# A change to a kernel

A Trainium2 kernel in raw Bass for eight cores. Each change is traced through the code before it is run; then its result is given, and at the end why.

## The inputs

From the reference program:

~~~python
D_MODEL = 1024
BATCH = 8
SEQ = 2048
DEPTH = 1
ATTN_HEADS = 8
QK_NOPE_DIM = 64
QK_ROPE_DIM = 32
QK_HEAD_DIM = QK_NOPE_DIM + QK_ROPE_DIM
V_HEAD_DIM = 64
Q_LORA_RANK = D_MODEL // 4
KV_LORA_RANK = D_MODEL // 8
ROPE_THETA = 10000.0
Q_BLOCK = 128
ATTN_WIDTH = ATTN_HEADS * V_HEAD_DIM
SSM_HEADS = 8
SSM_HEAD_DIM = 64
SSM_INNER = SSM_HEADS * SSM_HEAD_DIM
SSM_GROUPS = 2
SSM_STATE = 128
SSM_CONV = 5
SSM_CHUNK = 128
SSM_CONV_CH = SSM_INNER + 2 * SSM_GROUPS * SSM_STATE
D_MIX = ATTN_WIDTH + SSM_INNER
D_FF = 4 * D_MODEL
EPS = 1e-6
IN_SPLITS = (Q_LORA_RANK, KV_LORA_RANK, QK_ROPE_DIM, SSM_INNER, SSM_CONV_CH, 2 * SSM_HEADS)
IN_WIDTH = Q_LORA_RANK + KV_LORA_RANK + QK_ROPE_DIM + SSM_INNER + SSM_CONV_CH + 2 * SSM_HEADS
def setup_inputs(seed: int = 0) -> dict:
    key = jax.random.key(seed)
    ks = jax.random.split(key, 24)
    f32 = jnp.float32
    def nrm(k, shape, fan_in):
        return jax.random.normal(k, shape, f32) * (fan_in ** -0.5)
    def gain(k, shape):
        return 1.0 + 0.02 * jax.random.normal(k, shape, f32)
    x = jax.random.normal(ks[0], (BATCH, SEQ, D_MODEL), f32)
    positions = (jnp.arange(SEQ, dtype=jnp.int32)[None, :]
                 + jax.random.randint(ks[1], (BATCH, 1), 0, 4096, dtype=jnp.int32))
    a_log_fwd = jnp.log(jax.random.uniform(ks[13], (DEPTH, SSM_HEADS), f32, 1.0, 16.0))
    a_log_bwd = jnp.log(jax.random.uniform(ks[14], (DEPTH, SSM_HEADS), f32, 1.0, 16.0))
    def dt_bias(k):
        dt = jnp.exp(jax.random.uniform(k, (DEPTH, SSM_HEADS), f32, np.log(1e-3), np.log(1e-1)))
        return dt + jnp.log(-jnp.expm1(-dt))
    return {
        'x': x,
        'positions': positions,
        'ln_mix_g': gain(ks[2], (DEPTH, D_MODEL)),
        'w_in': nrm(ks[3], (DEPTH, D_MODEL, IN_WIDTH), D_MODEL),
        'q_a_norm_g': gain(ks[4], (DEPTH, Q_LORA_RANK)),
        'w_uq': nrm(ks[5], (DEPTH, Q_LORA_RANK, ATTN_HEADS * QK_HEAD_DIM), Q_LORA_RANK),
        'kv_a_norm_g': gain(ks[6], (DEPTH, KV_LORA_RANK)),
        'w_ukv': nrm(ks[7], (DEPTH, KV_LORA_RANK, ATTN_HEADS * (QK_NOPE_DIM + V_HEAD_DIM)), KV_LORA_RANK),
        'q_norm_g': gain(ks[8], (DEPTH, QK_HEAD_DIM)),
        'k_norm_g': gain(ks[9], (DEPTH, QK_HEAD_DIM)),
        'attn_out_norm_g': gain(ks[10], (DEPTH, ATTN_WIDTH)),
        'conv_w': nrm(ks[11], (DEPTH, SSM_CONV, 1, SSM_CONV_CH), SSM_CONV),
        'conv_b': 0.02 * jax.random.normal(ks[12], (DEPTH, SSM_CONV_CH), f32),
        'a_log_fwd': a_log_fwd,
        'a_log_bwd': a_log_bwd,
        'dt_bias_fwd': dt_bias(ks[15]),
        'dt_bias_bwd': dt_bias(ks[16]),
        'd_skip': gain(ks[17], (DEPTH, SSM_HEADS)),
        'ssm_norm_g': gain(ks[18], (DEPTH, SSM_INNER)),
        'w_out': nrm(ks[19], (DEPTH, D_MIX, D_MODEL), D_MIX),
        'ln_mlp_g': gain(ks[20], (DEPTH, D_MODEL)),
        'w_mlp_up': nrm(ks[21], (DEPTH, D_MODEL, D_FF), D_MODEL),
        'w_mlp_down': nrm(ks[22], (DEPTH, D_FF, D_MODEL), D_FF),
    }
~~~

## The kernel

This version passes the check below. Parts that the changes do not touch are left out, as marked.

~~~python
import math
from contextlib import ExitStack
import numpy as np
import concourse.bass as bass
import concourse.mybir as mybir
from concourse.bass_utils import run_bass_kernel_spmd
F32 = mybir.dt.float32
BF16 = mybir.dt.bfloat16
I32 = mybir.dt.int32
AF = mybir.ActivationFunctionType
ALU = mybir.AluOpType
AX = mybir.AxisListType
S = 2048
D = 1024
NT = 16
EPS = 1e-6
IN_W = 1968
C_LNMIX, C_LNMLP, C_QA, C_KVA, C_GK, C_GQ, C_GATT, C_GSSM, C_CONVB, C_CONVW, NCOL = 0, 8, 16, 18, 19, 20, 21, 29, 33, 41, 81
B_DTB, B_ALOG, B_DSKIP, B_GQR, B_GKR, B_INVF, NBC = 0, 16, 32, 40, 72, 104, 120
NEG = -30000.0
MAGIC = 12582912.0
TWO_PI = 2.0 * math.pi
C1 = 6.28125
C2 = TWO_PI - C1
def build_nc():
    nc = bass.Bass("TRN2", target_bir_lowering=False)
    x_d = nc.dram_tensor("x", [S, D], F32, kind="ExternalInput").ap()
    pos_d = nc.dram_tensor("pos", [128, NT], I32, kind="ExternalInput").ap()
    pcol_d = nc.dram_tensor("pcol", [128, NCOL], F32, kind="ExternalInput").ap()
    pbc_d = nc.dram_tensor("pbc", [128, NBC], F32, kind="ExternalInput").ap()
    cb_d = nc.dram_tensor("cb", [2, D], F32, kind="ExternalInput").ap()
    w_in_d = nc.dram_tensor("w_in", [D, IN_W], F32, kind="ExternalInput").ap()
    w_uq_d = nc.dram_tensor("w_uq", [256, 768], F32, kind="ExternalInput").ap()
    w_ukv_d = nc.dram_tensor("w_ukv", [128, 1024], F32, kind="ExternalInput").ap()
    w_out_d = nc.dram_tensor("w_out", [D, D], F32, kind="ExternalInput").ap()
    w_up_d = nc.dram_tensor("w_up", [D, 4096], F32, kind="ExternalInput").ap()
    w_dn_d = nc.dram_tensor("w_dn", [4096, D], F32, kind="ExternalInput").ap()
    out_d = nc.dram_tensor("out", [S, D], F32, kind="ExternalOutput").ap()
    T, A, V, G, Y = nc.tensor, nc.scalar, nc.vector, nc.gpsimd, nc.sync
    with ExitStack() as es:
        sem = lambda name: es.enter_context(nc.semaphore(name))
        sb = lambda name, shape, dt=F32: es.enter_context(nc.sbuf_tensor("s_" + name, shape, dt))
        s_a, s_v, s_g = sem("a_own"), sem("v_own"), sem("g_own")
        own = {"a": 0, "v": 0, "g": 0}
        def a_then(ins):
            own["a"] += 1
            ins.then_inc(s_a, 1)
            A.wait_ge(s_a, own["a"])
        def v_then(ins):
            own["v"] += 1
            ins.then_inc(s_v, 1)
            V.wait_ge(s_v, own["v"])
        def g_then(ins):
            own["g"] += 1
            ins.then_inc(s_g, 1)
            G.wait_ge(s_g, own["g"])
        def bc(ap, n, axis, shape):
            return ap.unsqueeze(axis).to_broadcast(shape)
# ... lines 59 to 61 left out
        ident_b = sb("ident_b", [128, 128], BF16)
# ... lines 63 to 65 left out
        QT = sb("QT", [128, 4, 8, 512], BF16)
        hT = sb("hT", [128, 8, S], BF16)
        BIG = sb("BIG", [128, 2, NT, 512])
        BIGb = BIG[:].bitcast(BF16)
        KT = BIGb[0:96, 1].rearrange("p a b -> p (a b)").rearrange("p (h s) -> p h s", s=S)
# ... lines 71 to 73 left out
        Y.dma_start(out=pcol[:], in_=pcol_d).then_inc(d_par, 16)
        Y.dma_start(out=pbc[:], in_=pbc_d).then_inc(d_par, 16)
        Y.dma_start(out=posi[:], in_=pos_d).then_inc(d_par, 16)
        PAR = 48
        g_then(G.memset(ident_f, 1.0))
        g_then(G.affine_select(out=ident_f, in_=ident_f, pattern=[[1, 128]], compare_op=ALU.is_equal,
                               fill=0.0, base=0, channel_multiplier=-1))
# ... lines 81 to 84 left out
        CONST = 4
        def tk(t):
            return slice(t * 128, (t + 1) * 128)
        def xs(c):
            return BIGb[:, 0, c, 0:512]
        def bct(i, c):
            return BIGb[:, 0, c, 512 + i * 128:512 + (i + 1) * 128]
        def zact(c):
            return BIGb[:, 1, c, 0:512]
        def prevb(c):
            return BIGb[:, 1, c, 512:1024]
        def b_tm(g, c):
            return QT[:, 2 + c // 8, 4 + c % 8 // 2, c % 2 * 256 + g * 128:c % 2 * 256 + (g + 1) * 128]
# ... lines 98 to 100 left out
        with ExitStack() as ph:
            sbp = lambda name, shape, dt=F32: ph.enter_context(nc.sbuf_tensor("s_" + name, shape, dt, side="right"))
            Vt = sbp("Vt", [128, NT, 8, 65], BF16)
            wB = sbp("wB", [128, 8, 1040], BF16)
            with ExitStack() as ph2:
                sb2 = lambda name, shape, dt=F32: ph2.enter_context(nc.sbuf_tensor("s_" + name, shape, dt))
                ps2 = lambda name, shape, dt=F32: ph2.enter_context(nc.psum_tensor("p_" + name, shape, dt))
# ... lines 108 to 153 left out
                def sp1():
                    for t in range(NT):
                        if t >= 3:
                            Y.wait_ge(g_xn, t - 2)
                        Y.dma_start(out=xt[t % 3][:], in_=x_d[tk(t), :]).then_inc(d_x[t % 3], 16)
                def pool_set():
                    for dc in range(8):
                        G.dma_start(out=wA[:, dc, :], in_=w_in_d[dc * 128:(dc + 1) * 128, 0:416]).then_inc(d_wA, 16)
                    G.dma_start(out=wuq[:], in_=w_uq_d.rearrange("(c p) n -> p c n", p=128)).then_inc(d_wq, 16)
                    G.dma_start(out=wukv[:], in_=w_ukv_d).then_inc(d_wq, 16)
# ... lines 164 to 176 left out
                def dve_wq():
                    V.wait_ge(d_wq, 32)
                    V.tensor_tensor(wuq[:], wuq[:], bc(pcol[:, C_QA:C_QA + 2], 768, 2, [128, 2, 768]), ALU.mult).then_inc(v_wq, 1)
                    V.tensor_scalar(wukv[:], wukv[:], pcol[:, C_KVA:C_KVA + 1], None, ALU.mult).then_inc(v_wq, 1)
# ... lines 181 to 362 left out
                def pool1():
# ... lines 364 to 373 left out
                    for step in range(NT + 7):
# ... lines 375 to 414 left out
                        if 0 <= t < NT:
                            S_ = st[:, t, :]
# ... lines 417 to 431 left out
            sbS = lambda name, shape, dt=F32: phS.enter_context(nc.sbuf_tensor("s_" + name, shape, dt))
# ... lines 433 to 436 left out
            PREP = sbS("PREP", [128, 4, 256])
            TAB = sbS("TAB", [128, 3232])
# ... lines 439 to 454 left out
            with ExitStack() as ph3:
                sb3 = lambda name, shape, dt=F32: ph3.enter_context(nc.sbuf_tensor("s_" + name, shape, dt, side="right"))
                ps3 = lambda name, shape, dt=F32: ph3.enter_context(nc.psum_tensor("p_" + name, shape, dt))
                NPL, NPT = 3, 6
# ... lines 459 to 463 left out
                PT = [sb3(f"PT{i}", [128, 512], BF16) for i in range(NPT)]
# ... lines 465 to 480 left out
                N_IT = 4 * 8 * NT
                STEPS = N_IT + 32
                CC = (4, 5, 6, 7, 0, 1, 2, 3)
                OFF = 16
                PACE = [("D", t, 0, 0) for t in range(NT)]
# ... lines 486 to 489 left out
                def conv_ps(i, j):
                    return psX if i == 7 and j % 2 == 1 else psC
                PR = 484
                def beside(step):
                    return PACE[step - OFF] if 0 <= step - OFF < len(PACE) else ("", 0, 0, 0)
                def at(step, first, every, n):
                    k, r = divmod(step - first, every)
                    return k if r == 0 and 0 <= k < n else None
                def split(i):
                    return i // 128, i // 16 % 8, i % 16
# ... lines 500 to 623 left out
                def dve_conv():
                    V.tensor_scalar(cw2[:].rearrange("p k c -> p (k c)"), pcol[:, C_CONVW:C_CONVW + 40], 0.5, None, ALU.mult).then_inc(v_brow, 1)
                    V.wait_ge(d_cb, 16)
                    v_then(V.tensor_scalar(brow[:], cbr, 0.5, None, ALU.mult))
                    V.wait_ge(g_m2, 1)
                    v_then(V.tensor_scalar(cbh, brow[:], m2[:, 0:1], None, ALU.mult))
                    V.scalar_tensor_tensor(brow[:], cbr, 0.5, cbh, ALU.mult, ALU.subtract).then_inc(v_brow, 1)
                def sp2():
                    Y.wait_ge(v_QT, NT)
                    Y.wait_ge(a_KT, NT)
                    Y.dma_start(out=cbr, in_=cb_d).then_inc(d_cb, 16)
# ... lines 635 to 734 left out
                def pool2():
# ... lines 736 to 754 left out
                    g_then(G.tensor_tensor(ident3[:], ident_b[:, 0:32], ident_b[:, 32:64], ALU.add))
                    G.tensor_tensor(ident3[:], ident3[:], ident_b[:, 64:96], ALU.add).then_inc(g_set, 1)
                    for qc in range(4):
                        G.wait_ge(v_ssa, qc + 1)
# ... lines 759 to 774 left out
        wo = phO.enter_context(nc.sbuf_tensor("s_wo", [128, 8, D], BF16, side="right"))
        t1 = sbS("t1", [128, 2, 512])
        ss6 = sbS("ss6", [128, NT])
        rl = [t1[:].rearrange("p a b -> p (a b)").bitcast(BF16)[:, 512 * i:512 * (i + 1)] for i in range(2)]
        NFG = 8
        U_N = 12
        d_wo, v_wo = sem("d_wo"), sem("v_wo")
        d_wup, d_wdn = [sem("d_wup0"), sem("d_wup1")], [sem("d_wdn0"), sem("d_wdn1")]
        a_hT6, p_u, a_rl, g_act, p_dn, v_acc, d_out = sem("a_hT6"), sem("p_u"), sem("a_rl"), sem("g_act"), sem("p_dn"), sem("v_acc"), sem("d_out")
        with ExitStack() as ps_all:
            psn = lambda name, shape, dt=F32: ps_all.enter_context(nc.psum_tensor("p_" + name, shape, dt))
            ps_z = [psn(f"ps_z{i}", [128, 512]) for i in range(2)]
            ps_y = psn("ps_y", [128, 512])
            ps_yo = psn("ps_yo", [128, 512])
            ps_st = psn("ps_st", [128, 512])
# ... lines 790 to 793 left out
            def wup0(dc):
                return QT[:, dc // 4, 4 + dc % 4, :]
            def wdn0(fc, half):
                return QT[:, 2 + fc // 2, 4 + fc % 2 * 2 + half, :]
            def actT(fc, tb):
                return QT[:, tb, fc, :]
            def load_wup0(fg):
                for a in range(2):
                    G.dma_start(out=QT[:, a, 4:8, :], in_=w_up_d[a * 512:(a + 1) * 512, fg * 512:(fg + 1) * 512].rearrange("(c p) f -> p c f", p=128)).then_inc(d_wup[0], 16)
            def load_wdn0(fg):
                for a in range(2):
                    G.dma_start(out=QT[:, 2 + a, 4:8, :].rearrange("p (c h) n -> p c (h n)", h=2),
                                in_=w_dn_d[fg * 512 + a * 256:fg * 512 + (a + 1) * 256, :].rearrange("(c p) n -> p c n", p=128)).then_inc(d_wdn[0], 16)
            def gains_up(fg):
                sl = fg % 2
                V.wait_ge(d_wup[sl], (32, 16)[sl] * (fg // 2 + 1))
                for dc in range(8):
                    w = wup0(dc) if sl == 0 else wup1[:, dc, :]
                    V.tensor_scalar(w, w, pcol[:, C_LNMLP + dc:C_LNMLP + dc + 1], None, ALU.mult).then_inc(v_gup, 1)
            def relu(iu):
                A.wait_ge(p_u, iu + 1)
                if iu >= 2:
                    A.wait_ge(g_act, iu - 1)
                A.activation(rl[iu % 2], psU[iu % 4][:], AF.Relu).then_inc(a_rl, 1)
            def square(iu):
                G.wait_ge(a_rl, iu + 1)
                if iu >= 16:
                    G.wait_ge(p_dn, 32 * (iu // 16 - 1) + 8 * (iu // 4 % 4 + 1))
                G.tensor_tensor(actT(iu % 4, iu // 4 % 4), rl[iu % 2], rl[iu % 2], ALU.mult).then_inc(g_act, 1)
            with ExitStack() as ph5:
                sb5 = lambda name, shape, dt=F32: ph5.enter_context(nc.sbuf_tensor("s_" + name, shape, dt))
# ... lines 825 to 838 left out
                xn6 = [TABb[:, 2080 + 1024 * i:3104 + 1024 * i] for i in range(2)]
                h8 = lambda ap: ap.rearrange("p (h d) -> p h d", d=64)
                p_t4, a_tr, p_z, a_z, p_cb, a_cb = sem("p_t4"), sem("a_tr"), sem("p_z"), sem("a_z"), sem("p_cb"), sem("a_cb")
                g_xw, p_st, v_sm, v_st, a_pv = sem("g_xw"), sem("p_st"), sem("v_sm"), sem("v_st"), sem("a_pv")
                p_zz, a_e = [sem("p_zzf"), sem("p_zzb")], [sem("a_ef"), sem("a_eb")]
                v_M, g_xd, p_y, p_yo, v_t1, g_ts, v_u = [sem("v_M0"), sem("v_M1")], sem("g_xd"), sem("p_y"), sem("p_yo"), sem("v_t1"), sem("g_ts"), sem("v_u")
                g_yg, a_sq5, g_r5, a_yn, p_tr, a_mx = sem("g_yg"), sem("a_sq5"), sem("g_r5"), sem("a_yn"), sem("p_tr"), sem("a_mx")
                d_x6, p_o, v_xa = [sem("d_x6_0"), sem("d_x6_1")], [sem("p_o0"), sem("p_o1")], [sem("v_xa0"), sem("v_xa1")]
                a_xs, g_xn6, p_t6, v_e6, v_r6, v_gup = sem("a_xs"), sem("g_xn6"), sem("p_t6"), sem("v_e6"), sem("v_r6"), sem("v_gup")
                NB = NT - 1
                def pool_xw(n):
                    d_, c = (1, NT - 1 - n) if n < NB else (0, n - NB)
                    if n >= 2:
                        G.wait_ge(p_st, n - 1)
                    G.tensor_tensor(h8(xsw[n % 2][:]), h8(xs(c)), bc(wsb[:, d_, c, :], 64, 2, [128, 8, 64]), ALU.mult).then_inc(g_xw, 1)
                def pe_st(n):
                    c = NT - 1 - n if n < NB else n - NB
                    ps = ps_yo if n < NB and n % 2 == 1 else ps_st
                    T.wait_ge(g_xw, n + 1)
                    if n < NB and n >= 2:
                        T.wait_ge(v_st, n - 1)
                    if n >= NB:
                        T.wait_ge(v_st, n)
                    for g in range(2):
                        ins = T.matmul(ps[:, g * 256:(g + 1) * 256], lhsT=b_tm(g, c), rhs=xsw[n % 2][:, g * 256:(g + 1) * 256], start=True, stop=True)
                    ins.then_inc(p_st, 1)
                def dve_sm(n):
                    d_, c = (1, NT - 1 - n) if n < NB else (0, n - NB)
                    if n == 0 or n == NB:
                        return
                    V.wait_ge(v_st, n)
                    if n >= 2:
                        V.wait_ge(a_pv, n - 1)
                    V.tensor_tensor(h8(state[n % 2][:]), h8(state[(n - 1) % 2][:]), bc(cdec[:, d_, c, :], 64, 2, [128, 8, 64]), ALU.mult).then_inc(v_sm, 1)
                def dve_sa(n):
                    ps = ps_yo if n < NB and n % 2 == 1 else ps_st
                    V.wait_ge(p_st, n + 1)
                    if n == 0 or n == NB:
                        if n > 0:
                            V.wait_ge(a_pv, n - 1)
                        V.tensor_copy(state[n % 2][:], ps[:]).then_inc(v_st, 1)
                    else:
                        V.wait_ge(v_sm, n if n < NB else n - 1)
                        V.tensor_tensor(state[n % 2][:], state[n % 2][:], ps[:], ALU.add).then_inc(v_st, 1)
                def act_pv(n):
                    A.wait_ge(v_st, n + 1)
                    if n < NB:
                        A.copy(prevb(NT - 2 - n), state[n % 2][:]).then_inc(a_pv, 1)
                    else:
                        c = n - NB
                        if c >= 2:
                            A.wait_ge(p_yo, 2 * c)
                        A.copy(prevf[c % 2], state[n % 2][:]).then_inc(a_pv, 1)
                def pe_t4(n):
                    half, g = 1 - n // 2, n % 2
                    if n >= 2:
                        T.wait_ge(a_tr, n - 1)
                    for k in range(8):
                        ins = T.transpose(ps_z[n % 2][:].bitcast(BF16)[:, tk(k)], bct(g, 8 * half + k), ident_b[:])
                    ins.then_inc(p_t4, 1)
                def act_t4(n):
                    half, g = 1 - n // 2, n % 2
                    A.wait_ge(p_t4, n + 1)
                    A.copy(QT[:, 2 + half, 4:8, :].rearrange("p j (e k) -> p (j e) k", k=256)[:, :, g * 128:(g + 1) * 128],
                           ps_z[n % 2][:].bitcast(BF16).rearrange("p (t k) -> p t k", k=128)).then_inc(a_tr, 1)
                def pe_z(t):
                    if t >= 2:
                        T.wait_ge(a_z, t - 1)
                    for dc in range(8):
                        ins = T.matmul(ps_o6[t % 2][:], lhsT=hT[:, dc, tk(t)], rhs=QT[:, dc // 4, 4 + dc % 4, :], start=dc == 0, stop=dc == 7)
                    ins.then_inc(p_z, 1)
                def act_z(t):
                    A.wait_ge(p_z, t + 1)
                    A.activation(zact(t), ps_o6[t % 2][:], AF.Silu).then_inc(a_z, 1)
                def pe_cb(n):
                    q, g = divmod(n, 2)
                    T.wait_ge(a_tr, 4) if n < 2 else T.wait_ge(a_cb, n - 1)
                    for k in range(4):
                        ins = T.matmul(ps_z[g][:, tk(k)], lhsT=bct(g, 4 * q + k), rhs=bct(2 + g, 4 * q + k), start=True, stop=True)
                    ins.then_inc(p_cb, 1)
                def act_cb(n):
                    q, g = divmod(n, 2)
                    A.wait_ge(p_cb, n + 1)
                    A.wait_ge(p_z, 4 * q + 4)
                    A.copy(hT[:, g, q * 512:(q + 1) * 512], ps_z[g][:]).then_inc(a_cb, 1)
                ZST = 6
                def sp5():
                    Y.wait_ge(v_mixE, 8)
                    for t in range(NT):
                        if t >= 2:
                            Y.wait_ge(v_xa[0], t - 1)
                            Y.wait_ge(v_xa[1], t - 1)
                        Y.dma_start(out=xt6[t % 2][:], in_=x_d[tk(t), :]).then_inc(d_x6[t % 2], 16)
                def pe4():
                    T.wait_ge(a_E, N_IT)
                    T.wait_ge(v_si, 32)
                    T.wait_ge(g_wz, 8)
                    pe_t4(0)
                    pe_t4(1)
# ... lines 938 to 953 left out
                    def Z(d_, g, c):
                        if not 0 <= c < NT:
                            return
                        if c == 0 and g == 0:
                            T.wait_ge(a_cb, 8)
                            T.wait_ge(g_set, 5)
                        else:
                            T.wait_ge(a_e[d_], 2 * c + g)
                        zz, b, r = ps_z[d_], d_ * 4 + c // 4, c % 4 * 8 + g * 4
                        z3 = zz[:].rearrange("p (h l) -> p h l", l=128)
                        T.matmul(z3, lhsT=ident_b[:], rhs=bc(nmask[:, d_, :], 4, 1, [128, 4, 128]), start=True, stop=False, skip_group_check=True)
                        T.matmul(z3, lhsT=neguT3[:, b, :], rhs=bc(ident3[0:96, r:r + 4], 128, 2, [96, 4, 128]), start=False, stop=False, skip_group_check=True)
                        for hl in range(4):
                            ins = T.matmul(zz[:, tk(hl)], lhsT=ident3[0:96, r + hl:r + hl + 1].to_broadcast([96, 128]), rhs=acsT3[:, b, :],
                                           start=False, stop=hl == 3, skip_group_check=True)
                        ins.then_inc(p_zz[d_], 1)
                    def O(half, t):
                        if not 0 <= t < NT:
                            return
                        T.wait_ge(a_mx, t + 1)
                        if t == 0:
                            T.wait_ge(a_z, NT)
                            T.wait_ge(v_wo, 4)
                            T.wait_ge(v_mixE, 8)
                        else:
                            T.wait_ge(v_xa[half], t)
                        cs = slice(half * 512, (half + 1) * 512)
                        for j in range(4):
                            T.matmul(ps_o6[half][:], lhsT=QT[:, t // 4, j, tk(t % 4)], rhs=wo[:, j, cs], start=j == 0, stop=False)
                        for j in range(4):
                            ins = T.matmul(ps_o6[half][:], lhsT=mixs[t % 4][:, j, :], rhs=wo[:, 4 + j, cs], start=False, stop=j == 3)
                        ins.then_inc(p_o[half], 1)
                    def TR(c):
                        if not 0 <= c < NT:
                            return
                        T.wait_ge(a_yn, c + 1)
                        if c > 0:
                            T.wait_ge(a_mx, c)
                        if c > 2:
                            T.wait_ge(a_hT6, c - 2)
                        for j in range(4):
                            ins = T.transpose(ps_tr[:, tk(j)], ynb[c % 2][:, tk(j)], ident_b[:])
                        ins.then_inc(p_tr, 1)
                    def T6(t):
                        if not 0 <= t < NT:
                            return
                        T.wait_ge(g_xn6, t + 1)
                        T.wait_ge(a_mx, min(t + 3, NT))
                        if t > 0:
                            T.wait_ge(a_hT6, t)
                        for dc in range(8):
                            ins = T.transpose(ps_tr[:, tk(dc)], xn6[t % 2][:, tk(dc)], ident_b[:])
                        ins.then_inc(p_t6, 1)
                    def YO(g, c):
                        if not 0 <= c < NT:
                            return
                        if c == 0 and g == 0:
                            T.wait_ge(v_st, NB)
                            T.wait_ge(a_pv, NB)
                        if 2 * c + g > 0:
                            T.wait_ge(v_t1, 2 * c + g)
                        if c > 0:
                            T.wait_ge(a_pv, NB + c)
                        for d_ in range(2):
                            if (c, d_) in ((0, 0), (NT - 1, 1)):
                                continue
                            prev = prevf[(c - 1) % 2] if d_ == 0 else prevb(c)
                            ins = T.matmul(ps_yo[:, d_ * 256:(d_ + 1) * 256], lhsT=bct(2 + g, c), rhs=prev[:, g * 256:(g + 1) * 256], start=True, stop=True)
                        ins.then_inc(p_yo, 1)
                    def Y_(g, c):
                        if not 0 <= c < NT:
                            return
                        T.wait_ge(v_M[g], c + 1)
                        T.wait_ge(g_xd, c + 1)
                        if g == 0 and c > 0:
                            T.wait_ge(v_u, c)
                        T.matmul(ps_y[:, g * 256:(g + 1) * 256], lhsT=ident_b[:], rhs=xsd[c % 2][:, g * 256:(g + 1) * 256], start=True, stop=False, skip_group_check=True)
                        for hl in range(4):
                            h = g * 4 + hl
                            for d_ in range(2):
                                ins = T.matmul(ps_y[:, h * 64:(h + 1) * 64], lhsT=Mt[g][:, d_ * 4 + hl, :], rhs=xs(c)[:, h * 64:(h + 1) * 64], start=False,
                                               stop=hl == 3 and d_ == 1, skip_group_check=True)
                        ins.then_inc(p_y, 1)
                    def U(iu):
                        tb, fc = divmod(iu, 4)
                        if iu == 0:
                            T.wait_ge(a_e[0], 2 * NT)
                            T.wait_ge(v_gup, 8)
                        if iu == 1:
                            T.wait_ge(a_e[1], 2 * NT)
                        if iu == 2:
                            T.wait_ge(v_t1, 2 * NT)
                        if iu == 3:
                            T.wait_ge(v_u, NT)
                        if iu >= 4:
                            T.wait_ge(a_rl, iu - 3)
                        T.wait_ge(a_hT6, 4 * tb + 4)
                        for dc in range(8):
                            ins = T.matmul(psU[iu % 4][:], lhsT=wup0(dc)[:, tk(fc)], rhs=hT[:, dc, tb * 512:(tb + 1) * 512], start=dc == 0, stop=dc == 7)
                        ins.then_inc(p_u, 1)
                    for s in range(NT + 7):
                        Z(0, 0, s)
                        Z(1, 0, s)
                        O(0, s - 4)
                        YO(0, s - 1)
                        Z(0, 1, s)
                        Y_(0, s - 1)
                        TR(s - 3)
                        if 0 <= s - 1 < NB:
                            pe_st(NB + s - 1)
                        YO(1, s - 1)
                        Z(1, 1, s)
                        O(1, s - 4)
                        T6(s - 5)
                        Y_(1, s - 1)
                        if 0 <= s - NT - 1 < U_N // 2:
                            U(2 * (s - NT - 1))
                            U(2 * (s - NT - 1) + 1)
                    for iu in range(U_N, 16):
                        U(iu)
                def act4():
# ... lines 1075 to 1089 left out
                    def E(d_, g, c):
                        if not 0 <= c < NT:
                            return
                        A.wait_ge(p_zz[d_], 2 * c + g + 1)
                        if c > 0:
                            A.wait_ge(v_M[g], c)
                        A.activation(Et[g][:, d_ * 4:d_ * 4 + 4, :].rearrange("p h l -> p (h l)"), ps_z[d_][:], AF.Exp).then_inc(a_e[d_], 1)
                    def SQ(c):
                        if not 0 <= c < NT:
                            return
                        A.wait_ge(g_yg, c + 1)
                        if c >= 2:
                            A.wait_ge(p_tr, c - 1)
                        for g in range(2):
                            cs = slice(g * 256, (g + 1) * 256)
                            ins = A.activation(ynb[c % 2][:, cs], yg[c % 2][:, cs], AF.Square, scale=1.0 / 16, accum_out=ss5[:, c, g:g + 1])
                        ins.then_inc(a_sq5, 1)
                    def YN(c):
                        if not 0 <= c < NT:
                            return
                        A.wait_ge(g_r5, c + 1)
                        for g in range(2):
                            cs = slice(g * 256, (g + 1) * 256)
                            ins = A.mul(ynb[c % 2][:, cs], yg[c % 2][:, cs], ss5[:, c, 2 + g:3 + g])
                        ins.then_inc(a_yn, 1)
                    def MX(c):
                        if not 0 <= c < NT:
                            return
                        A.wait_ge(p_tr, c + 1)
                        if c >= 4:
                            A.wait_ge(p_o[0], c - 3)
                            A.wait_ge(p_o[1], c - 3)
                        A.copy(mixs[c % 4][:].rearrange("p j k -> p (j k)"), ps_tr[:, 0:512]).then_inc(a_mx, 1)
                    def XS(t):
                        if not 0 <= t < NT:
                            return
                        A.wait_ge(v_xa[0], t + 1)
                        A.wait_ge(v_xa[1], t + 1)
                        if t == 0:
                            A.wait_ge(p_yo, 2 * NT)
                        else:
                            A.wait_ge(a_xs, t)
                        A.activation(sq6, BIG[:, :, t, :], AF.Square, scale=D ** -0.5, accum_out=ss6[:, t:t + 1]).then_inc(a_xs, 1)
                    def HE(t):
                        if not 0 <= t < NT:
                            return
                        A.wait_ge(p_t6, t + 1)
                        A.copy(hT[:, :, tk(t)], ps_tr[:].rearrange("p (c k) -> p c k", k=128)).then_inc(a_hT6, 1)
                    for s in range(NT + 7):
                        E(0, 0, s)
                        if 0 <= s - 2 < NB:
                            act_pv(NB + s - 2)
                        E(1, 0, s)
                        YN(s - 3)
                        E(0, 1, s)
                        MX(s - 3)
                        E(1, 1, s)
                        SQ(s - 2)
                        HE(s - 5)
                        if s == NT + 1:
                            A.wait_ge(g_ts, NT)
                        if 0 <= s - NT - 1 < U_N // 2:
                            relu(2 * (s - NT - 1))
                            XS(3 * (s - NT - 1))
                            XS(3 * (s - NT - 1) + 1)
# ... lines 1155 to 1158 left out
                def dve4():
# ... lines 1160 to 1168 left out
                    def M(g, c):
                        if not 0 <= c < NT:
                            return
                        V.wait_ge(a_e[0], 2 * c + g + 1)
                        V.wait_ge(a_e[1], 2 * c + g + 1)
                        if c > 0:
                            V.wait_ge(p_y, 2 * c - 1 + g)
                        V.tensor_tensor(Mt[g][:], Et[g][:], bc(hT[:, g, tk(c)], 8, 1, [128, 8, 128]), ALU.mult).then_inc(v_M[g], 1)
                    def T1(g, c):
                        if not 0 <= c < NT:
                            return
                        V.wait_ge(p_yo, 2 * c + g + 1)
                        if g == 0 and c > 0:
                            V.wait_ge(g_ts, c)
                        lo, hi = (1, 2) if c == 0 else (0, 1) if c == NT - 1 else (0, 2)
                        V.tensor_tensor(t1[:, lo:hi, g * 256:(g + 1) * 256].rearrange("p d (h k) -> p d h k", k=64),
                                        ps_yo[:].rearrange("p (d h k) -> p d h k", d=2, k=64)[:, lo:hi],
                                        bc(eacs[:, lo:hi, c, g * 4:g * 4 + 4], 64, 3, [128, hi - lo, 4, 64]), ALU.mult).then_inc(v_t1, 1)
                    def U(c):
                        if not 0 <= c < NT:
                            return
                        V.wait_ge(g_ts, c + 1)
                        V.wait_ge(p_y, 2 * c + 2)
                        if c >= 2:
                            V.wait_ge(a_yn, c - 1)
                        V.tensor_tensor(yg[c % 2][:], t1s[:], ps_y[:], ALU.add).then_inc(v_u, 1)
                    def XA(half, t):
                        if not 0 <= t < NT:
                            return
                        cs = slice(half * 512, (half + 1) * 512)
                        V.wait_ge(d_x6[t % 2], 16 * (t // 2 + 1))
                        V.wait_ge(p_o[half], t + 1)
                        V.tensor_tensor(BIG[:, half, t, :], xt6[t % 2][:, cs], ps_o6[half][:], ALU.add).then_inc(v_xa[half], 1)
                    for s in range(NT + 7):
# ... lines 1203 to 1213 left out
                        if s == 4:
                            gains_up(0)
                    V.wait_ge(a_xs, NT)
                    V.tensor_scalar(ss6[:], ss6[:], EPS, None, ALU.add).then_inc(v_e6, 1)
                    V.wait_ge(v_e6, 1)
                    V.reciprocal(ss6[:], ss6[:]).then_inc(v_r6, 1)
                def pool4():
                    G.wait_ge(v_mixE, 8)
# ... lines 1222 to 1228 left out
                    def YG(c):
                        if not 0 <= c < NT:
                            return
                        G.wait_ge(v_u, c + 1)
                        if c == 0:
                            G.wait_ge(a_z, NT)
                        G.tensor_tensor(yg[c % 2][:], yg[c % 2][:], zact(c), ALU.mult).then_inc(g_yg, 1)
                    def R5(c):
                        if not 0 <= c < NT:
                            return
                        G.wait_ge(a_sq5, c + 1)
                        g_then(G.tensor_scalar(ss5[:, c, 2:4], ss5[:, c, 0:2], EPS, None, ALU.add))
                        G.tensor_tensor(ss5[:, c, 2:4], ss5[:, c, 2:4], mhalf[:, 0:2], ALU.pow).then_inc(g_r5, 1)
                    def PX(t):
                        if not 0 <= t < NT:
                            return
                        G.wait_ge(v_xa[0], t + 1)
                        G.wait_ge(v_xa[1], t + 1)
                        if t >= 2:
                            G.wait_ge(p_t6, t - 1)
                        G.tensor_copy(xn6[t % 2].rearrange("p (a b) -> p a b", b=512), BIG[:, :, t, :]).then_inc(g_xn6, 1)
                    def TS(c):
                        if not 0 <= c < NT:
                            return
                        G.wait_ge(v_t1, 2 * c + 2)
                        if c > 0:
                            G.wait_ge(v_u, c)
                        if c == 0:
                            G.tensor_copy(t1s[:], t1[:, 1]).then_inc(g_ts, 1)
                        elif c == NT - 1:
                            G.tensor_copy(t1s[:], t1[:, 0]).then_inc(g_ts, 1)
                        else:
                            G.tensor_tensor(t1s[:], t1[:, 0], t1[:, 1], ALU.add).then_inc(g_ts, 1)
                    def XD(c):
                        if not 0 <= c < NT:
                            return
                        if c >= 2:
                            G.wait_ge(p_y, 2 * c - 2)
                        G.tensor_tensor(h8(xsd[c % 2]), h8(xs(c)), bc(pbc[:, B_DSKIP:B_DSKIP + 8], 64, 2, [128, 8, 64]), ALU.mult).then_inc(g_xd, 1)
# ... lines 1268 to 1291 left out
            with ExitStack() as ph7:
                sb7 = lambda name, shape, dt=F32: ph7.enter_context(nc.sbuf_tensor("s_" + name, shape, dt))
                wup1 = sb7("wup1", [128, 8, 512], BF16)
                wdn1 = sb7("wdn1", [128, 4, D], BF16)
                wup = [wup0, lambda dc: wup1[:, dc, :]]
                wdn = [wdn0, lambda fc, half: wdn1[:, fc, half * 512:(half + 1) * 512]]
                def pool6():
                    G.wait_ge(a_hT6, NT)
                    for fg in range(NFG):
                        if fg + 1 < NFG:
                            sl = (fg + 1) % 2
                            if fg > 0:
                                G.wait_ge(p_u, 16 * fg)
                            if sl == 0:
                                load_wup0(fg + 1)
                            else:
                                G.dma_start(out=wup1[:], in_=w_up_d[:, (fg + 1) * 512:(fg + 2) * 512].rearrange("(c p) f -> p c f", p=128)).then_inc(d_wup[1], 16)
                            if fg > 0:
                                G.wait_ge(p_dn, 32 * fg)
                            if sl == 0:
                                load_wdn0(fg + 1)
                            else:
                                G.dma_start(out=wdn1[:], in_=w_dn_d[(fg + 1) * 512:(fg + 2) * 512, :].rearrange("(c p) n -> p c n", p=128)).then_inc(d_wdn[1], 16)
                        if fg > 0:
                            for iu in range(fg * 16, fg * 16 + 16):
                                square(iu)
                def pe6():
                    T.wait_ge(a_hT6, NT)
                    for fg in range(NFG):
                        sl = fg % 2
                        if fg > 0:
                            T.wait_ge(v_gup, 8 * (fg + 1))
                            for iu in range(fg * 16, fg * 16 + 16):
                                tb, fc = iu // 4 % 4, iu % 4
                                T.wait_ge(a_rl, iu - 3)
                                for dc in range(8):
                                    ins = T.matmul(psU[iu % 4][:], lhsT=wup[sl](dc)[:, tk(fc)], rhs=hT[:, dc, tb * 512:(tb + 1) * 512], start=dc == 0, stop=dc == 7)
                                ins.then_inc(p_u, 1)
                        T.wait_ge(d_wdn[sl], (32, 16)[sl] * (fg // 2 + 1))
                        for t in range(NT):
                            if t % 4 == 0:
                                T.wait_ge(g_act, 16 * fg + t + 4)
                            for half in range(2):
                                n = 32 * fg + 2 * t + half
                                if n == 0:
                                    T.wait_ge(v_st, 2 * NB)
                                if n == 2:
                                    T.wait_ge(v_xa[0], NT)
                                    T.wait_ge(v_xa[1], NT)
                                if n >= 4:
                                    T.wait_ge(v_acc, n - 3)
                                for fc in range(4):
                                    ins = T.matmul(psD[n % 4], lhsT=actT(fc, t // 4)[:, tk(t % 4)], rhs=wdn[sl](fc, half), start=fc == 0, stop=fc == 3)
                                ins.then_inc(p_dn, 1)
                def act6():
                    for iu in range(16, NFG * 16):
                        relu(iu)
                def dve6():
                    for n in range(NFG * 32):
                        t, half = n % 32 // 2, n % 2
                        V.wait_ge(p_dn, n + 1)
                        if n >= 32:
                            V.wait_ge(v_acc, n - 31)
                        if n == 0:
                            V.wait_ge(v_r6, 1)
                        V.scalar_tensor_tensor(BIG[:, half, t, :], psD[n % 4], ss6[:, t:t + 1], BIG[:, half, t, :], ALU.mult, ALU.add).then_inc(v_acc, 1)
                        if n % 32 == 23 and n // 32 + 1 < NFG:
                            gains_up(n // 32 + 1)
                def sp6():
                    for t in range(NT):
                        Y.wait_ge(v_acc, 32 * (NFG - 1) + 2 * (t + 1))
                        Y.dma_start(out=out_d[tk(t), :].rearrange("p (a b) -> p a b", b=512), in_=BIG[:, :, t, :]).then_inc(d_out, 16)
                    Y.wait_ge(d_out, 16 * NT)
# ... lines 1365 to 1403 left out
_NC_CACHE = {}
# ... lines 1405 to 1426 left out
~~~

## The check

Each version is built for the chip and then run in the instruction-level simulator with its race detector on. The run must end, and the outputs must be finite and agree with the reference within bounds. A version can fail by a data race, a semaphore race, a deadlock, NaN or inf, wrong values, a read of memory that it has not written, or a refusal by the build. The simulator fills memory that was never written with NaN and refuses most reads of bytes that still belong to an earlier tile.

## Change 1, to the kernel above

~~~diff
--- before.py
+++ after.py
@@ -780,7 +780,7 @@
         U_N = 12
         d_wo, v_wo = sem("d_wo"), sem("v_wo")
         d_wup, d_wdn = [sem("d_wup0"), sem("d_wup1")], [sem("d_wdn0"), sem("d_wdn1")]
-        a_hT6, p_u, a_rl, g_act, p_dn, v_acc, d_out = sem("a_hT6"), sem("p_u"), sem("a_rl"), sem("g_act"), sem("p_dn"), sem("v_acc"), sem("d_out")
+        d_hT6, p_u, a_rl, g_act, p_dn, v_acc, d_out = sem("d_hT6"), sem("p_u"), sem("a_rl"), sem("g_act"), sem("p_dn"), sem("v_acc"), sem("d_out")
         with ExitStack() as ps_all:
             psn = lambda name, shape, dt=F32: ps_all.enter_context(nc.psum_tensor("p_" + name, shape, dt))
             ps_z = [psn(f"ps_z{i}", [128, 512]) for i in range(2)]
@@ -842,9 +842,9 @@
                 g_xw, p_st, v_sm, v_st, a_pv = sem("g_xw"), sem("p_st"), sem("v_sm"), sem("v_st"), sem("a_pv")
                 p_zz, a_e = [sem("p_zzf"), sem("p_zzb")], [sem("a_ef"), sem("a_eb")]
                 v_M, g_xd, p_y, p_yo, v_t1, g_ts, v_u = [sem("v_M0"), sem("v_M1")], sem("g_xd"), sem("p_y"), sem("p_yo"), sem("v_t1"), sem("g_ts"), sem("v_u")
-                g_yg, a_sq5, g_r5, a_yn, p_tr, a_mx = sem("g_yg"), sem("a_sq5"), sem("g_r5"), sem("a_yn"), sem("p_tr"), sem("a_mx")
+                g_yg, a_sq5, g_r5, a_yn, d_mix = sem("g_yg"), sem("a_sq5"), sem("g_r5"), sem("a_yn"), sem("d_mix")
                 d_x6, p_o, v_xa = [sem("d_x6_0"), sem("d_x6_1")], [sem("p_o0"), sem("p_o1")], [sem("v_xa0"), sem("v_xa1")]
-                a_xs, g_xn6, p_t6, v_e6, v_r6, v_gup = sem("a_xs"), sem("g_xn6"), sem("p_t6"), sem("v_e6"), sem("v_r6"), sem("v_gup")
+                a_xs, g_xn6, v_e6, v_r6, v_gup = sem("a_xs"), sem("g_xn6"), sem("v_e6"), sem("v_r6"), sem("v_gup")
                 NB = NT - 1
                 def pool_xw(n):
                     d_, c = (1, NT - 1 - n) if n < NB else (0, n - NB)
@@ -924,11 +924,24 @@
                 ZST = 6
                 def sp5():
                     Y.wait_ge(v_mixE, 8)
-                    for t in range(NT):
-                        if t >= 2:
-                            Y.wait_ge(v_xa[0], t - 1)
-                            Y.wait_ge(v_xa[1], t - 1)
-                        Y.dma_start(out=xt6[t % 2][:], in_=x_d[tk(t), :]).then_inc(d_x6[t % 2], 16)
+                    for step in range(NT + 6):
+                        c = step - 3
+                        if 0 <= c < NT:
+                            Y.wait_ge(a_yn, c + 1)
+                            if c >= 4:
+                                Y.wait_ge(p_o[0], c - 3)
+                                Y.wait_ge(p_o[1], c - 3)
+                            Y.dma_start_transpose(out=mixs[c % 4][:], in_=ynb[c % 2]).then_inc(d_mix, 16)
+                        t = step - 5
+                        if 0 <= t < NT:
+                            Y.wait_ge(g_xn6, t + 1)
+                            Y.dma_start_transpose(out=hT[:, :, tk(t)], in_=xn6[t % 2]).then_inc(d_hT6, 16)
+                        t = step - 3
+                        if 0 <= t < NT:
+                            if t >= 2:
+                                Y.wait_ge(v_xa[0], t - 1)
+                                Y.wait_ge(v_xa[1], t - 1)
+                            Y.dma_start(out=xt6[t % 2][:], in_=x_d[tk(t), :]).then_inc(d_x6[t % 2], 16)
                 def pe4():
                     T.wait_ge(a_E, N_IT)
                     T.wait_ge(v_si, 32)
@@ -970,7 +983,7 @@
                     def O(half, t):
                         if not 0 <= t < NT:
                             return
-                        T.wait_ge(a_mx, t + 1)
+                        T.wait_ge(d_mix, 16 * (t + 1))
                         if t == 0:
                             T.wait_ge(a_z, NT)
                             T.wait_ge(v_wo, 4)
@@ -983,27 +996,6 @@
                         for j in range(4):
                             ins = T.matmul(ps_o6[half][:], lhsT=mixs[t % 4][:, j, :], rhs=wo[:, 4 + j, cs], start=False, stop=j == 3)
                         ins.then_inc(p_o[half], 1)
-                    def TR(c):
-                        if not 0 <= c < NT:
-                            return
-                        T.wait_ge(a_yn, c + 1)
-                        if c > 0:
-                            T.wait_ge(a_mx, c)
-                        if c > 2:
-                            T.wait_ge(a_hT6, c - 2)
-                        for j in range(4):
-                            ins = T.transpose(ps_tr[:, tk(j)], ynb[c % 2][:, tk(j)], ident_b[:])
-                        ins.then_inc(p_tr, 1)
-                    def T6(t):
-                        if not 0 <= t < NT:
-                            return
-                        T.wait_ge(g_xn6, t + 1)
-                        T.wait_ge(a_mx, min(t + 3, NT))
-                        if t > 0:
-                            T.wait_ge(a_hT6, t)
-                        for dc in range(8):
-                            ins = T.transpose(ps_tr[:, tk(dc)], xn6[t % 2][:, tk(dc)], ident_b[:])
-                        ins.then_inc(p_t6, 1)
                     def YO(g, c):
                         if not 0 <= c < NT:
                             return
@@ -1047,7 +1039,7 @@
                             T.wait_ge(v_u, NT)
                         if iu >= 4:
                             T.wait_ge(a_rl, iu - 3)
-                        T.wait_ge(a_hT6, 4 * tb + 4)
+                        T.wait_ge(d_hT6, 64 * tb + 64)
                         for dc in range(8):
                             ins = T.matmul(psU[iu % 4][:], lhsT=wup0(dc)[:, tk(fc)], rhs=hT[:, dc, tb * 512:(tb + 1) * 512], start=dc == 0, stop=dc == 7)
                         ins.then_inc(p_u, 1)
@@ -1058,13 +1050,11 @@
                         YO(0, s - 1)
                         Z(0, 1, s)
                         Y_(0, s - 1)
-                        TR(s - 3)
                         if 0 <= s - 1 < NB:
                             pe_st(NB + s - 1)
                         YO(1, s - 1)
                         Z(1, 1, s)
                         O(1, s - 4)
-                        T6(s - 5)
                         Y_(1, s - 1)
                         if 0 <= s - NT - 1 < U_N // 2:
                             U(2 * (s - NT - 1))
@@ -1099,7 +1089,7 @@
                             return
                         A.wait_ge(g_yg, c + 1)
                         if c >= 2:
-                            A.wait_ge(p_tr, c - 1)
+                            A.wait_ge(d_mix, 16 * (c - 1))
                         for g in range(2):
                             cs = slice(g * 256, (g + 1) * 256)
                             ins = A.activation(ynb[c % 2][:, cs], yg[c % 2][:, cs], AF.Square, scale=1.0 / 16, accum_out=ss5[:, c, g:g + 1])
@@ -1112,14 +1102,6 @@
                             cs = slice(g * 256, (g + 1) * 256)
                             ins = A.mul(ynb[c % 2][:, cs], yg[c % 2][:, cs], ss5[:, c, 2 + g:3 + g])
                         ins.then_inc(a_yn, 1)
-                    def MX(c):
-                        if not 0 <= c < NT:
-                            return
-                        A.wait_ge(p_tr, c + 1)
-                        if c >= 4:
-                            A.wait_ge(p_o[0], c - 3)
-                            A.wait_ge(p_o[1], c - 3)
-                        A.copy(mixs[c % 4][:].rearrange("p j k -> p (j k)"), ps_tr[:, 0:512]).then_inc(a_mx, 1)
                     def XS(t):
                         if not 0 <= t < NT:
                             return
@@ -1130,11 +1112,6 @@
                         else:
                             A.wait_ge(a_xs, t)
                         A.activation(sq6, BIG[:, :, t, :], AF.Square, scale=D ** -0.5, accum_out=ss6[:, t:t + 1]).then_inc(a_xs, 1)
-                    def HE(t):
-                        if not 0 <= t < NT:
-                            return
-                        A.wait_ge(p_t6, t + 1)
-                        A.copy(hT[:, :, tk(t)], ps_tr[:].rearrange("p (c k) -> p c k", k=128)).then_inc(a_hT6, 1)
                     for s in range(NT + 7):
                         E(0, 0, s)
                         if 0 <= s - 2 < NB:
@@ -1142,10 +1119,8 @@
                         E(1, 0, s)
                         YN(s - 3)
                         E(0, 1, s)
-                        MX(s - 3)
                         E(1, 1, s)
                         SQ(s - 2)
-                        HE(s - 5)
                         if s == NT + 1:
                             A.wait_ge(g_ts, NT)
                         if 0 <= s - NT - 1 < U_N // 2:
@@ -1245,7 +1220,7 @@
                         G.wait_ge(v_xa[0], t + 1)
                         G.wait_ge(v_xa[1], t + 1)
                         if t >= 2:
-                            G.wait_ge(p_t6, t - 1)
+                            G.wait_ge(d_hT6, 16 * (t - 1))
                         G.tensor_copy(xn6[t % 2].rearrange("p (a b) -> p a b", b=512), BIG[:, :, t, :]).then_inc(g_xn6, 1)
                     def TS(c):
                         if not 0 <= c < NT:
@@ -1296,7 +1271,7 @@
                 wup = [wup0, lambda dc: wup1[:, dc, :]]
                 wdn = [wdn0, lambda fc, half: wdn1[:, fc, half * 512:(half + 1) * 512]]
                 def pool6():
-                    G.wait_ge(a_hT6, NT)
+                    G.wait_ge(d_hT6, 16 * NT)
                     for fg in range(NFG):
                         if fg + 1 < NFG:
                             sl = (fg + 1) % 2
@@ -1316,7 +1291,7 @@
                             for iu in range(fg * 16, fg * 16 + 16):
                                 square(iu)
                 def pe6():
-                    T.wait_ge(a_hT6, NT)
+                    T.wait_ge(d_hT6, 16 * NT)
                     for fg in range(NFG):
                         sl = fg % 2
                         if fg > 0:
~~~

### Trace

1. Hunks in order.
   - `a_hT6` becomes `d_hT6`, a DMA semaphore counted in 16s.
   - `p_tr` and `a_mx` go and `d_mix` comes; `p_t6` goes.
   - `sp5` now runs `NT + 6` steps: transpose of `ynb[c % 2]` into `mixs[c % 4]`, transpose of `xn6[t % 2]` into `hT[:, :, tk(t)]`, then the x load.
   - `O` waits `d_mix` at 16(t+1). `TR` and `T6` go, with `MX` and `HE` on ScalarE.
   - `U` waits `d_hT6` at 64·tb+64. `SQ` waits `d_mix` at 16(c-1), and `PX` waits `d_hT6` at 16(t-1).
   - `pool6` and `pe6` wait `d_hT6` at 256.

2. Are the transposes legal? Both come from the sync queue, write SBUF, and move bf16 on 128 partitions. The second source starts at `TABb` element 2080, byte 4160 = 130·32, and its slot stride is 2048 bytes, so 32-byte alignment holds relative to the base of `TAB`. `hT[:, :, tk(t)]` starts at multiples of 256 bytes. The declarations of `ynb` and `mixs` are left out. Uses such as `mixs[t % 4][:, j, :]` and `ynb[c % 2][:, tk(j)]` fit [128,4,128] and [128,512]. The expected layout is `out[p,j,k] = in[k, 128j+p]`, which is what the removed transposes and copies gave. How the builder maps the 3-D destination is not shown, so no refusal is derived.

3. Do two transpose streams overlap? Every printed transpose DMA is on `Y`, one stream. The Trainium skill, in "DMA: Bandwidth & Descriptors", warns about different descriptor streams and says ordinary DMAs beside a transpose need nothing. The corruption it describes does not arise from these lines.

4. Can `sp5` block itself?
   - Step 3: it waits `a_yn` 1, issues mix 0, then load 0. Load 0 needs no step-3 result other than that queue position.
   - Step 5: mix 2, then `g_xn6` 1. `PX(0)` needs `XA(0)`, hence `O(0)` and load 0; mix 0 and load 0 were issued at step 3.
   - Step 10: mix 7 needs `p_o` at 4, hence `O(3)`. That needs mix 3 (step 6) and `XA(2)`, whose load was at step 5. Then hT 5 needs load 5 and mix 5, both from step 8.
   - Last, step 20: hT 15 needs mix 15 and load 15, both from step 18.
   - `SQ(c)` needs mix c-2, issued at step c+1, and runs before `YN(c)`. That dependency points backward.
   No cycle appears in the printed lines; the loop orders of `dve4` and `pool4` are partly left out.

5. What did the removed waits protect? `TR` and `T6` arbitrated `ps_tr`, which the printed new lines no longer write until `psD`, perhaps. Reuse of `mixs` keeps both `p_o` waits at c-3. Overwriting `hT` at chunk t still needs `M(0,t)` and `M(1,t)` to have read it. `g_xn6` t+1 follows `XA(t)`, `O(t)`, mix t, `a_yn` t+1, `YG(t)`, `U(t)` on VectorE and `p_y` 2t+2. `Y_` waits both `v_M` counts, so those reads are over. `pe_z` reads are over through `a_z` at NT in `YG(0)`. What else shares the bytes of `mixs` cannot be told while its declaration is left out.

6. Are the numeric thresholds right? Each transpose adds 16. `O(t)` at 16(t+1) names mixes 0..t; `U` for `tb` 3 asks 256 for 16 transposes; `PX(t)` at 16(t-1) names hT 0..t-2, the last user of slot t%2. All totals are reachable and name the intended DMA if completions are counted in order.

7. Are the completions in order? One DMA semaphore now serves a series of transfers. The skill's DMA page says completion is not FIFO per issuing engine, that each participating engine posts its own +1, and that a wait at 16(k+1) can pass early when the next DMA on the same semaphore is already in flight. The question becomes whether mix c+1 can be issued before mix c is known complete.

8. First trips on `d_mix`. Mix 0 issues after `a_yn` 1 at step 3. At step 4, mix 1 waits only `a_yn` 2. `YN(1)` needs `R5(1)`, hence `SQ(1)`, hence `g_yg` 2. `SQ(1)` has no `d_mix` wait because c < 2. Load 0 between them is merely issued. Nothing holds mix 1 until mix 0 has landed. Both can be in flight with the semaphore at 0, while `O(0, 0)` waits for 16. Eight increments from mix 0 and eight from mix 1 meet it, with part of `mixs[0]` unwritten.

9. A middle trip: mix 7 after mix 6.
   - `a_yn` 8 needs `SQ(7)`, which waits `d_mix` 96: mixes 0..5.
   - The `p_o` waits at 4 give mix 3.
   - The preceding step's hT 4 waits `g_xn6` 5, which leads through `O(4)` to mix 4; its load 6 waits `v_xa` 5, also mix 4.
   None covers mix 6. The wait for 96 itself can be met while mix 5 is partial, because mix 6 may be contributing. `SQ(7)` then overwrites `ynb[1]`, which mix 5 may still read.

10. The same test on `d_hT6`. hT 1 needs `g_xn6` 2. `PX(1)` has no `d_hT6` wait since t < 2, and `XA(1)` depends on mix 1, not hT 0. So hT 0 and hT 1 may coexist. Then `PX(2)` waiting for 16 can pass on mixed increments and overwrite `xn6[0]`. In the middle, `PX(6)` waits 80, covering hT 0..4, while hT 5 may be in flight. The final waits at 256 are full totals and are sound; `U` at 64 for `tb` 0 can be met with hT 4 helping.

11. Is there an exemption in the kernel's style? Its x loads alternate `d_x[t % 3]` and `d_x6[t % 2]`, with slot-release waits before each reuse. The printed waits for `d_wq` at 32 and the final `d_out` at 256 ask for complete totals. The intermediate waits on `d_mix` and `d_hT6` have no such separation, and the Tensor queue's program order does not order DMA completions.

12. Forecast. The first ambiguous waits are `O(0, 0)` on `d_mix` at 16 and, on ScalarE, `SQ(2)` at 16, both early in the loop. `d_hT6` follows with the same defect. Stale data or a data race would be the consequence, but the root and first reportable fault is a wait that different DMAs' increments can meet. The remaining doubt is whether the detector treats transposes of one queue as ordered, plus the unprinted allocation of `mixs`. A semaphore race is the forecast.

Verdict before the run: it fails with a semaphore race (chance of passing: 14 in 100).

### Result

The version failed with a semaphore race.

~~~text
SemaphoreRace: SP (I-12545) increments semaphore 227:d_mix from 16 to 32 and is not ordered after PE (I-9839)'s wait for it >= 16, which can be met by SP (I-12542) (incremented it to 16) and also by this update: on hardware the wait may pass after either.
~~~

## Trying a fix

Step 8 found it: PE's wait for d_mix at 16 is in `O(0, 0)`, SP (I-12542) is mix 0 and SP (I-12545) is mix 1, raising 16 to 32. Step 10 found the same on `d_hT6`. Each transpose must follow its predecessor's full count.

~~~diff
--- before.py
+++ after.py
@@ -929,4 +929,6 @@
                         if 0 <= c < NT:
                             Y.wait_ge(a_yn, c + 1)
+                            if c > 0:
+                                Y.wait_ge(d_mix, 16 * c)
                             if c >= 4:
                                 Y.wait_ge(p_o[0], c - 3)
@@ -936,4 +938,6 @@
                         if 0 <= t < NT:
                             Y.wait_ge(g_xn6, t + 1)
+                            if t > 0:
+                                Y.wait_ge(d_hT6, 16 * t)
                             Y.dma_start_transpose(out=hT[:, :, tk(t)], in_=xn6[t % 2]).then_inc(d_hT6, 16)
                         t = step - 3
~~~

Each transpose now follows all increments that any wait for a lower multiple of 16 counts, on both semaphores. The added waits name only transfers already issued from the same queue, so they close no cycle, and they take no space. The remaining doubt is a second fault hidden by the first: the layout that the 3-D destination receives, or bytes shared through declarations that are left out. A pass is likely. Chance of passing: 82 in 100.

The patched version passed the check.

The run bears out that the two added waits cure the fault on both semaphores; the patched version was not run on a chip. They give up the overlap of successive transposes of one kind. "Each transpose must follow its predecessor's full count" holds only while they share a semaphore; one per slot would also do. "PE's wait for d_mix at 16 is in `O(0, 0)`" is not certain: `O(1, 0)` waits for 16 too.

## Why change 1 failed

The deciding rule is on the Trainium skill's DMA page: completion is not FIFO per issuing engine. So where a wait asks for the count of the earlier of two transfers alone, the two need a semaphore each, or the earlier one has to be known to have landed before the later is issued, as by a wait for its full count between them; a wait for the total of both needs neither. Before the change `a_mx` and `a_hT6` came from ScalarE copies, one increment each in program order. A chip could be harmed: `O` could read part of `mixs` before it lands (not run).

The trace in hindsight. Steps 7, 8 and 10 decided it and hold. The message settles step 12's doubt for this wait: the detector does not treat the increments of mix 0 and mix 1, transposes of one queue, as ordered. The pass settles step 2's open question about the 3-D destination for the builder and the simulator.

Step 10's second fault on `d_hT6` was real by the code, though not reported. The patched version mends it with the wait for `16 * t`; no run tested that hunk alone. Step 5's remark on `psD` is a guess over left-out lines.

To carry over. Where several DMAs count on one semaphore, as when they replace an engine's copies, check for each intermediate wait that the next DMA on that semaphore cannot be issued before the earlier one is known to have landed.
